# A change to a kernel

A Trainium2 kernel in Tile. Each change is traced through the code before it is run; then its result is given, and at the end why.

## The inputs

From the reference program:

~~~python
D_MODEL = 1024
BATCH = 1
SEQ = 512
DEPTH = 2
N_MEM = 256
NORM_EPS = 1e-6
NEG_INF = -1e30
ATTN_BLOCK = 128
LRU_WIDTH = 1024
LRU_BLOCKS = 16
LRU_BLOCK_DIM = LRU_WIDTH // LRU_BLOCKS
CONV_WIDTH = 4
LRU_C = 8.0
LRU_A_MIN = 0.9
LRU_A_MAX = 0.999
DIL_GROUPS = ((128, 1), (512, 4), (2048, 16))
DIL_HEADS = 4
DIL_HEAD_DIM = 128
DIL_WIDTH = DIL_HEADS * DIL_HEAD_DIM
DIL_QKV = len(DIL_GROUPS) * DIL_WIDTH
MEM_HEADS = 4
MEM_HEAD_DIM = 64
MEM_WIDTH = MEM_HEADS * MEM_HEAD_DIM
NSA_HEADS = 16
NSA_KV_GROUPS = 2
NSA_HEADS_PER_GROUP = NSA_HEADS // NSA_KV_GROUPS
NSA_HEAD_DIM = 64
NSA_WIDTH = NSA_HEADS * NSA_HEAD_DIM
NSA_KV = NSA_KV_GROUPS * NSA_HEAD_DIM
CMP_BLOCK = 32
CMP_STRIDE = 16
SLC_BLOCK = 64
SLC_TOP_N = 8
WIN_SIZE = 512
PHI_HIDDEN = 256
SEL_FORCE = 1e6
N_EVEN = (DEPTH + 1) // 2
N_ODD = DEPTH // 2
HAWK_IN_SPLITS = (LRU_WIDTH, LRU_WIDTH, DIL_QKV, DIL_QKV, DIL_QKV, DIL_WIDTH, MEM_WIDTH, MEM_WIDTH)
HAWK_IN = sum(HAWK_IN_SPLITS)
MEM_LEN = 256
def setup_inputs(seed=0):
    out = dict(first_inputs(seed))
    for name, value in second_inputs(seed + 1).items():
        if name != "x":
            out[name + "_2"] = value
    return out
def setup_inputs(seed=0):
    import zlib
    import numpy as np
    out = dict(_drawn_inputs(seed))
    spreads = {}
    factors = {'hawk_norm': 5.693,
     'hawk_gate_a_b': 8.0,
     'hawk_gate_x_b': 8.0,
     'hawk_mem_norm': 8.0,
     'nsa_norm': 7.273,
     'nsa_pe_k': 8.0,
     'nsa_pe_v': 2.949,
     'nsa_mem_norm': 8.0,
     'mem_2': 3.609,
     'lambda_q1_2': 4.649,
     'lambda_k1_2': 4.924,
     'lambda_q2_2': 8.0,
     'lambda_k2_2': 6.804,
     'diff_subln_g_2': 38.924,
     'w_mem_kv_2': 3.529,
     'w_br_mem_2': 3.528,
     'router_bias_2': 6.895}
    for name, (base, spread) in spreads.items():
        noise = np.random.default_rng([zlib.crc32(name.encode()), seed]).standard_normal(out[name].shape)
        drawn = base * np.exp(spread * noise) if base else spread * noise
        out[name] = __import__('jax').numpy.asarray(drawn.astype(out[name].dtype))
    for name, factor in factors.items():
        out[name] = (out[name] * factor).astype(out[name].dtype)
    return out
~~~

## The kernel

This version passes the check below. Parts that the changes do not touch are left out, as marked.

~~~python
import math
from contextlib import ExitStack, contextmanager, nullcontext
import concourse.bass as bass
import concourse.tile as tile
from concourse import mybir
from concourse.masks import make_identity
F32 = mybir.dt.float32
F32R = mybir.dt.float32r
BF16 = mybir.dt.bfloat16
I32 = mybir.dt.int32
AF = mybir.ActivationFunctionType
OP = mybir.AluOpType
# ... lines 13 to 15 left out
P = 128
T = 512
D = 1024
# ... lines 19 to 36 left out
T2 = (26, 29, 45, 26)
def slopes(n):
    return [float(2.0 ** (-8.0 * (i + 1) / n)) for i in range(n)]
class K:
    def __init__(self, tc, I, es):
        self.tc, self.nc, self.I = tc, tc.nc, I
        pool = lambda name, bufs=1, **kw: es.enter_context(tc.tile_pool(name=name, bufs=bufs, **kw))
        self.cp = pool("const")
        self.wp = pool("work")
        self.dp = pool("dram", space=DRAM)
        self.n = self.m = 0
# ... lines 48 to 54 stand in the diff
        with pool("e") as self.eh, pool("") as self.ph, pool("p", space=PSUM) as self.pp:
            yield
        self.eh, self.ph, self.pp, self.bufs = old
    def t2(self, dt=F32, name="t"):
# ... lines 59 to 66 stand in the diff
    def x2(self):
        return [self.t2(F32, "x") for _ in range(2)]
    def keep(self, shape, dt=F32, name="k"):
        return self.wp.tile([P] + list(shape), dt, name=name, tag=name, bufs=1)
    def small(self, shape, dt=F32, name="s", bufs=3):
        return self.ph.tile([P] + list(shape), dt, name=name, tag=name, bufs=bufs)
    def pj(self, name="pj"):
        return self.pp.tile([P, 512], F32, name=name, tag="pj", bufs=self.bufs["pj"])
    def ps(self, name="ps"):
        return self.pp.tile([P, 512], F32, name=name, tag="ps", bufs=self.bufs["ps"])
    def pt(self, name="pt"):
        return self.pp.tile([P, 512], F32, name=name, tag="pt", bufs=self.bufs["pt"])
    def po(self, name="po"):
        return self.pp.tile([P, 512], F32, name=name, tag="po", bufs=self.bufs["po"])
# ... lines 81 to 89 left out
    def after(self, marks):
        with self.tc.issue_after(marks[0].ins), self.tc.issue_after(marks[1].ins):
            yield
# ... lines 93 to 105 left out
    def behind(self):
        if self.last:
            self.last[1] -= 1
            with self.tc.issue_after(self.last[0].ins):
                yield self.nc.scalar
            if not self.last[1]:
                self.last = None
        else:
            yield self.nc.sync
    def chunk(self, pieces, kt=4):
        raw = self.wp.tile([P, 4, 256], F32, name="wr", tag="wr", bufs=4)
        wh = self.wp.tile([P, 4, 256], F32R, name="wh", tag="wh", bufs=3)
        wl = self.wp.tile([P, 4, 256], F32R, name="wl", tag="wl", bufs=3)
        c = 0
        eng = self.nc.gpsimd if self.last else self.nc.vector
# ... lines 121 to 125 left out
        with self.after(self.hold) if self.hold else nullcontext():
# ... lines 127 to 141 left out
    def mm3(self, ps, a, b, first, last):
        mm = self.nc.tensor.matmul
        mm(ps, a[0], b[0], start=first, stop=False)
        mm(ps, a[0], b[1], start=False, stop=False)
        mm(ps, a[1], b[0], start=False, stop=last)
    def fm(self, w, x, n=512, cols=2):
        for j in range(cols):
            ps = self.pj()
# ... lines 150 to 152 left out
            yield ps
# ... lines 154 to 167 left out
    def rsqrt(self, y, v, n):
# ... lines 169 to 174 left out
        for _ in range(3):
# ... lines 176 to 181 left out
    def rms(self, xs, q=None, eps=1e-6):
        nc = self.nc
        n = len(xs)
        s = self.small([4, 2], name="rms")
        q = q or self.t2(F32, "sq")
        for a, x in enumerate(xs):
            for h in range(2):
                sq = nc.scalar.activation(q, x[h], AF.Square, accum_out=s[:, h, a:a + 1])
        nc.vector.tensor_tensor(s[:, 2, :n], s[:, 0, :n], s[:, 1, :n], op=OP.add)
        nc.vector.tensor_scalar(s[:, 2, :n], s[:, 2, :n], 1.0 / D, eps, op0=OP.mult, op1=OP.add)
        self.rsqrt(s[:, 3, :n], s[:, 2, :n], n)
        d = self.small([2, P], name="diag", bufs=2)
        for a in range(n):
            dg = nc.vector.tensor_scalar(d[:, a], self.ident, s[:, 3, a:a + 1], None, op0=OP.mult)
        self.rms_end = [sq, dg]
        return s[:, 3], d
# ... lines 198 to 202 left out
    def features(self, xs, i0, out, g=None, b=None, diag=None):
        nc = self.nc
        c = slice(i0 * P, (i0 + 2) * P)
        for k in range(0, 8, 2):
            ps = self.pt()
            for u in range(2):
                f = (k + u) % 4 * P
                for a in range(2):
                    self.turn(ps[:, (2 * u + a) * P:(2 * u + a + 1) * P], xs[a][k // 4][:, f:f + P], diag and diag[a])
            for u in range(2):
                if len(out) < 8:
                    out.append(self.xt())
                h, l = [v[:, c] for v in out[k + u]]
                src = ps[:, u * 256:(u + 1) * 256]
                gk = 1.0 if g is None else g[:, k + u:k + u + 1]
                if b is not None:
                    t = self.t2(F32, "xb")[:, :256]
                    if u:
                        nc.vector.tensor_scalar(t, src, gk, b[:, k + u:k + u + 1], op0=OP.mult, op1=OP.add)
                    else:
                        nc.scalar.activation(t, src, AF.Identity, scale=gk, bias=b[:, k + u:k + u + 1])
                    self.hi(h, t)
                    self.lo(l, t, h)
                else:
                    self.hi(h, src, gk)
                    self.lo(l, src, h, gk)
# ... lines 229 to 233 left out
    def constants(self):
        nc, I, cp = self.nc, self.I, self.cp
        self.ident = cp.tile([P, P], F32, name="ident")
# ... lines 237 to 244 left out
        self.vec = {}
# ... lines 246 to 259 left out
        for r, src, n in srcs:
# ... lines 261 to 263 left out
            dst = cp.tile([P, n], F32, name=f"vec{len(self.vec)}")
            ps = self.pt()
            nc.tensor.transpose(ps[:, :n], src[:n], self.ident[:n, :n])
            nc.vector.tensor_copy(dst[:, :n], ps[:, :n])
            c = 0
            for name, a, m in r:
                self.vec[name, a // 8] = dst[:, c:c + m]
                c += m
            if r is rows[0]:
                yield
    def distances(self, causal):
        nc = self.nc
        t = self.ph.tile([P, 896], F32, name="pd")
# ... lines 277 to 285 left out
    def mem_x(self, name, gain, halves=None, pair=None):
        nc = self.nc
        def own():
            t = self.t2(F32R, "mx")
            return t[:, :256], t[:, 256:]
        pair = pair or own
        xs = []
        for i in range(2):
# ... lines 294 to 296 left out
            xs.append(m)
        diag = [None, None]
        if gain is not None:
            if self.mem_diag is None:
                self.mem_diag = self.ph.tile([P, 2, P], F32, name="memd")
                self.nc.gpsimd.tensor_copy(self.mem_diag, self.rms(xs, halves and halves()[0])[1])
            diag = [self.mem_diag[:, i] for i in range(2)]
        out = []
        for k in range(8):
# ... lines 306 to 308 left out
            h, l = pair()
# ... lines 310 to 312 left out
            out.append((h, l))
        return out
    def mem_kv(self, x, W, hd):
        nc = self.nc
        kw = 4 * hd
        khs, kls = [], []
        for c in range(0, kw, 256):
# ... lines 320 to 322 left out
            for j, ps in enumerate(self.fm(w, x, n=256)):
                if hd == 128:
# ... lines 325 to 333 left out
            if hd == 128:
                khs += h
                kls += l
        vs = [self.mk("mv") for _ in range(2)]
        for c in range(0, kw, 256):
            w = self.wcols(W, kw + c)
            ps = self.pj()
# ... lines 341 to 351 left out
    def qstack(self, ps, scale, n=512):
        out = []
        for a in range(2):
# ... lines 355 to 357 left out
            sc = scale[a] if isinstance(scale, list) else scale
            self.hi(hh, src, sc)
            self.lo(q[(1 - a) * 64:(2 - a) * 64, :n], src, hh, sc)
            out.append(q)
# ... lines 362 to 372 left out
    def softmax_neg(self, e, ps, bias, m, l, scale=1.0):
        nc = self.nc
        nc.vector.tensor_tensor_reduce(out=e, in0=ps, in1=bias, scale=scale, scalar=3e38, op0=OP.add, op1=OP.min,
                                       accum_out=m)
        nc.scalar.activation(e, e, AF.Exp, scale=-1.0, bias=m, accum_out=l)
# ... lines 378 to 384 stand in the diff
            for a in range(2):
                self.scores(ps[:, a * 256:(a + 1) * 256], q, kh[h], kl[h], i + a, 256)
            nc.vector.tensor_reduce(s[:, i:i + 2], ps.rearrange("p (a k) -> p a k", a=2), axis=AX.X, op=OP.max,
# ... lines 388 to 396 left out
        for j in range(2):
            pt = self.pt()
            for i in range(4):
                nc.tensor.transpose(pt[:, i * P:(i + 1) * P], e[:, i * 256 + j * P:i * 256 + (j + 1) * P], self.ident)
            t = self.t2(F32, "pT")
            nc.scalar.copy(t, pt)
            pts.append(t)
        for j in range(2):
            nc.tensor.matmul(po, vs[j][:, h * hd:(h + 1) * hd], pts[j], start=j == 0, stop=j == 1)
    def silu2(self, ps, n=512):
        nc = self.nc
        t = self.t2(F32, "sz")[:, :n]
        nc.scalar.activation(t, ps, AF.Tanh, scale=0.5)
        nc.vector.scalar_tensor_tensor(t, t, 1.0, ps, op0=OP.add, op1=OP.mult)
        return t
    def out_proj(self, y, W, k0, xs):
        nc = self.nc
        for c in range(0, D, 256):
            w = self.wcols(W, c, k0=k0, kt=len(y))
            for i in range(0, 4, 2):
                ps = self.pj()
# ... lines 418 to 421 left out
    def out_pairs(self, y, W, k0, xs, scale, after, each=None):
        nc = self.nc
        side = iter(())
        late = []
        for i in range(0, 4, 2):
            for c in range(0, D, 256):
                w = self.wcols(W, c, k0=k0, kt=len(y))
                ps = self.pj()
# ... lines 430 to 433 left out
                for step in late:
                    next(step, None)
                if each:
                    late = late[-1:] + [each(i, c)]
                next(side, None)
            if i:
                for _ in range(2):
                    for step in late:
                        next(step, None)
            side = after(i)
# ... lines 444 to 447 left out
    def dilated_masks(self):
        nc, cp = self.nc, self.ph
# ... lines 450 to 465 left out
    def hawk(self, x, after, prep, masks, rest):
        nc, I = self.nc, self.I
# ... lines 468 to 474 left out
        self.hold = None
        with self.after(start):
            mx = self.mem_x("mem", self.vec["hawk_mem_norm", 0], *prep)
        with self.after(end):
            for _ in rest:
                pass
# ... lines 481 to 483 left out
        kv = self.mem_kv(mx, I["hawk_w_mem_kv"][0], 64)
        yb += self.dilated(W, x, 1, sl, nscale, *masks)
        last = self.last_pe
        yb += self.mem_branch(x, W, 7168, kv, 64, 0.125)
        xs = [self.load_x(I["x"][0], i) for i in range(4)]
# ... lines 489 to 491 left out
        for name in ("hawk_gate_a_w", "hawk_gate_x_w"):
            t = self.et("gw")[:, :D].rearrange("p (c j) -> p c j", c=8)
# ... lines 494 to 497 left out
            gw.append(t)
        cw, cb = self.vec["hawk_conv_w", 0], self.vec["hawk_conv_b", 0]
        hb = self.ph.tile([P, 8], F32, name="hb")
        nc.vector.tensor_scalar(hb, self.vec["hawk_gate_x_b", 0], 0.5, None, op0=OP.mult)
        ya = []
        for c4 in range(0, 8, 2):
# ... lines 504 to 537 left out
            for c in range(c4, c4 + 2):
# ... lines 539 to 545 left out
                sz = self.silu2(pz)
                nc.vector.tensor_tensor(sz, sz, u, op=OP.mult)
                ya.append(self.split(sz, 0.5))
        mx = self.mem_x("mem", self.vec["nsa_mem_norm", 0], *prep)
        for _ in self.out_pairs(ya, I["hawk_w_out"][0], 0, xs, 1.0, lambda i: after(xs, i)):
            pass
        return mx
    def dilated(self, W, x, sp, sl, nscale, dx, d1, d2):
        nc = self.nc
        st = [self.small([4, 2, 2], name=f"st{g}") for g in range(3)]
        es = [[None] * 2 for _ in range(3)]
        for g in range(3):
            w = self.wcols(W, 2048 + g * 512 + sp * 256)
            qs, ks = [], []
# ... lines 560 to 576 left out
            for a in range(2):
                slope = sl[g * 4 + sp * 2 + a]
                bt = self.ph.tile([P, 384], F32, name="bt", tag="bt", bufs=2)
                if g == 0:
                    nc.scalar.activation(bt, dx, AF.Copy, scale=slope)
                    e = self.et("de")
                    for h in range(2):
                        ps = self.ps()
                        for b in range(2):
                            i = 2 * h + b
                            k0 = max(i - 1, 0) * P
                            nc.tensor.matmul(ps[:, b * 256:(b + 1) * 256], qs[a][:, i * P:(i + 1) * P],
# ... lines 589 to 594 left out
                else:
# ... lines 596 to 598 left out
                    for f in range(4):
                        o = slice(f * P, (f + 1) * P)
                        nc.tensor.matmul(ps[:, o], qs[a][:, o], ks[a][:, o], start=True, stop=True)
# ... lines 602 to 604 left out
                es[g][a] = e
# ... lines 606 to 610 left out
        for order in range(2):
# ... lines 612 to 628 left out
            wt.append(w)
        vt = []
        for g in range(3):
            v = [self.t2(F32, "dv").rearrange("p (i c) -> p i c", i=2) for _ in range(2)]
            w = self.wcols(W, 5120 + g * 512 + sp * 256)
            for i in range(0, 4, 2):
                ps = self.pj()
# ... lines 636 to 639 left out
            vt.append(v)
        zw = self.fm(self.wcols(W, 6656 + sp * 256), x)
        yb = []
        for a in range(2):
            pts = {}
            for g in range(3):
                n = 256 if g == 0 else P
                for i in range(4):
                    e = es[g][a][:, i * n:(i + 1) * n]
                    nc.vector.tensor_scalar(e, e, wt[min(g, 1)][:, i, g, a:a + 1], None, op0=OP.mult)
                for part in ((0, 1) if g == 0 else (0,)):
                    pt = self.pt()
                    for i in range(part, 4):
                        c = i * n + (P if (g == 0 and part == 0 and i) else 0)
                        nc.tensor.transpose(pt[:, i * P:(i + 1) * P], es[g][a][:, c:c + P], self.ident)
# ... lines 655 to 657 left out
            po = self.po()
            first = True
            for g in range(3):
                for i in range(4):
                    dst = po[:, i * P:(i + 1) * P] if g == 0 else po.rearrange("p (j f) -> p f j", f=4)[:, i]
                    for part in ((0, 1) if g == 0 and i else (0,)):
                        self.last_pe = nc.tensor.matmul(
                            dst, vt[g][(i - part) // 2][:, (i - part) % 2, a * P:(a + 1) * P], pts[g, part][:, i * P:(i + 1) * P],
                            start=first, stop=g == 2 and i == 3, skip_group_check=True)
                        first = False
            sz = self.silu2(next(zw))
            nc.vector.tensor_tensor(sz, sz, po, op=OP.mult)
            yb.append(self.split(sz, 0.5))
        return yb
    def mem_branch(self, x, W, c0, kv, hd, scale):
        nc = self.nc
        qs = []
        for ps in self.fm(self.wcols(W, c0), x):
            qs += self.qstack(ps, scale)
        zw = self.fm(self.wcols(W, c0 + 256), x)
        y = []
        for a in range(2):
            po = self.po()
            for b in range(2):
                self.mem_attn(qs[2 * a + b], kv, 64, 2 * a + b, po[b * 64:(b + 1) * 64], b)
            sz = self.silu2(next(zw))
            nc.vector.tensor_tensor(sz, sz, po, op=OP.mult)
            y.append(self.split(sz, 0.5))
        return y
    def compress_in(self, psk, psv):
        nc, I = self.nc, self.I
        X = []
        for name, ps in (("nsa_pe_k", psk), ("nsa_pe_v", psv)):
            xt = self.et("cx")[:, :D].rearrange("p (m g n) -> p m g n", m=16, g=2)
            nc.vector.memset(xt[:, :, :, 31:32], 0.0)
            pe = self.vec[name, 0]
# ... lines 694 to 696 left out
                                  ap=[list(ps[g * 64:(g + 1) * 64].ap[0]), [2, 16], [16, 31]])
                    nc.vector.tensor_tensor(xt[l * 64:(l + 1) * 64, :, g, :31], src,
                                            pe[l * 64:(l + 1) * 64, :, None].to_broadcast([64, 16, 31]), op=OP.add)
            X.append(xt)
# ... lines 701 to 707 stand in the diff
                raw = self.wp.tile([P, 4, 256], F32, name="wr", tag="wr", bufs=4)
                nc.sync.dma_start(raw, I[name][0][c * 512:(c + 1) * 512].rearrange("(k p) c -> p k c", p=P))
                w1[b] = raw
            for k in range(4):
                m = 4 * c + k
                for b in range(2):
                    nc.tensor.matmul(ph[b * 64:(b + 1) * 64, :256], X[b][:, m].rearrange("p g n -> p (g n)"),
                                     w1[b][:, k], start=m == 0, stop=m == 15)
            yield
        h = self.silu2(ph[:, :256], 256)
        pt = self.pt()
        for k in range(2):
            nc.tensor.transpose(pt[:, k * P:(k + 1) * P], h[:, k * P:(k + 1) * P], self.ident)
# ... lines 721 to 733 left out
        vm = []
        for g in range(2):
            v = self.small([2, 64], name=f"vm{g}")
# ... lines 737 to 739 left out
            vm.append(v)
        out.extend((pk, vm))
    def nsa(self, x, src, kv, after, prep):
        nc, I, cp = self.nc, self.I, self.ph
# ... lines 744 to 750 left out
        ksh = [self.ph.tile([P, 544], F32R, name="ksh", tag="xa", bufs=4) for _ in range(2)]
        ksl = [self.ph.tile([P, 544], F32R, name="ksl", tag="xa", bufs=4) for _ in range(2)]
        kwh = [self.rt("kwh", F32R) for _ in range(2)]
        kwl = [self.rt("kwl", F32R) for _ in range(2)]
        w = self.wcols([(W, 1280, 128), (W, 1536, 128)], 0)
        for b, ps in enumerate(self.fm(w, x)):
# ... lines 757 to 761 left out
        vt = [self.rt("nv").rearrange("p (a c) -> p a c", a=2) for _ in range(2)]
        for i in range(0, 4, 2):
            ps = self.pj()
            self.tm2(w, x, [lambda u, b=b: u[:, (i + b) * P:(i + b + 1) * P] for b in range(2)], ps)
            nc.scalar.copy(vt[i // 2], ps.rearrange("p (a c) -> p a c", a=2))
        G = cp.tile([P, 4, 48], F32, name="G")
        ps = next(self.fm(self.wcols(W, 1792, 128), x, cols=1))
        gl = self.t2(F32, "gl")
        nc.vector.tensor_copy(gl[:48], ps[:48])
        pt = self.pt()
        for i in range(4):
            nc.tensor.transpose(pt[:, i * 48:(i + 1) * 48], gl[:48, i * P:(i + 1) * P], self.ident[:48, :48])
# ... lines 774 to 783 left out
        next(steps)
        for _ in self.nsa_proj(x, W, 0, sl, side):
            next(steps, None)
        for _ in steps:
            pass
        pk, vm = cmp
        for g in range(2):
# ... lines 791 to 809 stand in the diff
        xs = [self.load_x(src, i) for i in range(4)]
        for _ in self.out_pairs(y, I["nsa_w_out"][0], 0, xs, 1.0, lambda i: after(xs, i)):
            pass
        return mx
    def nsa_proj(self, x, W, c, sl, out):
        qs, sz = [], []
        for j, ps in enumerate(self.fm(self.wcols(W, c * 256), x)):
            qs += self.qstack(ps, [-0.125 / sl[c * 4 + 2 * j + a] for a in range(2)])
            yield
        for ps in self.fm(self.wcols(W, 1840 + c * 256), x):
            sz.append(self.silu2(ps))
# ... lines 821 to 838 stand in the diff
            ps = self.ps()
            lo = 32 if i == 3 else 0
            m = max(256, 32 + n - lo)
            self.scores(ps[:, :m], q, ksh[g][:, lo:], ksl[g][:, lo:], i, m)
            self.softmax_neg(es[0][:, off[i]:off[i] + n], ps[:, 32 - lo:32 - lo + n], pd[:, b0:b0 + n],
# ... lines 844 to 851 left out
            self.softmax_neg(es[1][:, off[i]:off[i] + n], ps[:, :n], pd[:, b0:b0 + n],
# ... lines 853 to 857 left out
        for br in range(2):
            for i in range(4):
                e = es[br][:, off[i]:off[i] + (i + 1) * P]
                nc.vector.tensor_scalar(e, e, st[:, 1, br, i:i + 1], None, op0=OP.mult)
        if b:
            m = self.small([2, 4, 2], name="cm")
            nc.vector.tensor_reduce(m[:, 0], scv, axis=AX.X, op=OP.min)
            nc.vector.tensor_tensor(scv, scv, m[:, 0, :, :, None].to_broadcast([P, 4, 2, 32]), op=OP.subtract)
            for u in range(2):
                nc.scalar.activation(scv[:, :, u], scv[:, :, u], AF.Exp, scale=-sl[h - 1 + u])
            nc.vector.tensor_reduce(m[:, 1], scv, axis=AX.X, op=OP.add)
# ... lines 869 to 913 stand in the diff
        pos = p.tile([P, 4], I32, name="pos")
        nc.sync.dma_start(pos, self.I["positions_2"][0].rearrange("(i p) -> p i", p=P))
        tmp = self.rt("rc")
# ... lines 917 to 924 left out
        for which, quarter in ((0, 0.25), (2, 0.0)):
            r = trig[:, which]
# ... lines 927 to 973 left out
    def diff_proj(self, x, W, c, out):
        nc = self.nc
        def tok(w, ip):
            ps = self.pj()
# ... lines 978 to 981 left out
        for ip in range(2):
            t = [self.t2(F32, "kr") for _ in range(2)]
            self.rope(tok(w, ip), ip, t)
            kr += t
            yield
        w = self.wcols(W, c * 256)
        for ip in range(2):
            t = self.t2(F32, "qr")
            self.rope(tok(w, ip), ip, [t])
            qr.append(t)
            if ip == 0:
                ks = []
                for hh in range(4):
                    pt = self.pt()
                    for i in range(4):
                        nc.tensor.transpose(pt[:, i * P:(i + 1) * P], kr[i][:, hh * P:(hh + 1) * P], self.ident)
                    ks.append(self.split(pt, 1.0, "k"))
            yield
        w = self.wcols(W, 2048 + c * 256)
        vt, qs = [], []
        for ip in range(2):
# ... lines 1003 to 1005 left out
            vt.append(v.rearrange("p (b c) -> p b c", b=2))
            if ip == 0:
                for pair in range(2):
                    pt = self.pt()
                    for i in range(4):
                        nc.tensor.transpose(pt[:, i * P:(i + 1) * P],
                                            qr[i // 2][:, (i % 2) * 256 + pair * P:(i % 2) * 256 + (pair + 1) * P], self.ident)
                    qs += self.qstack(pt, -0.125)
            else:
                out.append((qs, ks, vt))
            yield
    def diff_head(self, l, b, qkv, gs, ya):
        nc = self.nc
        off = (0, 128, 384, 768)
        qs, ks, vt = qkv
        st = self.small([2, 2, 4], name="dst")
        es = [self.et("be") for _ in range(2)]
        for i in range(4):
            n = (i + 1) * P
            m = max(256, n)
            for u in range(2):
                ps = self.ps()
                kh, kl = ks[2 * b + u]
                self.scores(ps[:, :m], qs[2 * b + u], kh, kl, i, m)
                self.softmax_neg(es[u][:, off[i]:off[i] + n], ps[:, :n], self.cm[:, 384 - i * P:384 - i * P + n],
# ... lines 1031 to 1039 left out
        po = self.po()
        late = []
        for grp in ((0,), (1, 3), (2,), ()):
# ... lines 1043 to 1053 left out
            late = [(j, i, t[:, o * P:(o + 1) * P]) for o, (j, i) in enumerate(pairs)]
        ss = self.small([2, 4], name="ss")
        on = self.t2(F32, "on")
# ... lines 1057 to 1064 left out
        yield
        pt = self.pt()
        for i in range(4):
            nc.tensor.transpose(pt[:, i * P:(i + 1) * P], on[:, i * P:(i + 1) * P], self.ident)
        t = self.t2(F32, "yt")
        self.hi(t, pt, gs)
        ya.append(t)
    def diff_attn(self, l, x, W, fill):
        gs = self.small([1], name="gs", bufs=1)
        self.nc.vector.tensor_scalar(gs, self.vec["diff_subln_g_2", 0][:, l:l + 1], 1.0 - self.lam_init[l], None, op0=OP.mult)
        ya, qkv = [], []
        for _ in self.diff_proj(x, W, 0, qkv):
            pass
        for c in range(4):
            side = self.diff_proj(x, W, c + 1, qkv) if c < 3 else fill
            heads = [self.diff_head(l, b, qkv[c], gs, ya) for b in range(2)]
            for step in ORDER:
                if step < 2:
                    next(heads[step], None)
                else:
                    next(side, None)
        return ya
    def conv_branch(self, l, x, W):
        nc = self.nc
        cw = self.vec["conv_w_2", 0][:, l * 12:(l + 1) * 12]
        y = []
        for c in range(2):
            us = []
            for ps in self.fm(self.wcols(W, 4096 + c * 256), x):
                u = self.t2(F32, "cu")
                nc.scalar.copy(u, ps)
                us.append(u)
            vs = []
            for j, ps in enumerate(self.fm(self.wcols(W, 3584 + c * 256), x)):
                z = self.et("cz")[:, :544]
# ... lines 1100 to 1107 left out
                vs.append(v)
            for j, ps in enumerate(self.fm(self.wcols(W, 3072 + c * 256), x)):
                nc.vector.tensor_tensor(vs[j], vs[j], ps, op=OP.mult)
                y.append(self.split(vs[j]))
        return y
    def mem_branch2(self, kv, x, W):
        y = []
        for c in range(2):
            qs = [self.split(ps, float(128 ** -0.5), "q") for ps in self.fm(self.wcols(W, 4608 + c * 256), x)]
            for a in range(2):
                po = self.po()
                self.mem_attn(qs[a], kv, 128, 2 * c + a, po, 0)
                y.append(self.split(po))
        return y
    def gated(self, y, wb, gates, m):
        nc = self.nc
        for c in range(4):
            ts = gates(c)
            for j, ps in enumerate(self.fm(self.wcols(wb, c * 256, kt=len(y)), y)):
                t = ts[j]
                nc.vector.scalar_tensor_tensor(t, t, 1.0, ps, op0=OP.add, op1=OP.mult)
                if len(m) <= 2 * c + j:
                    m.append(t)
                else:
                    nc.vector.tensor_tensor(m[2 * c + j], m[2 * c + j], t, op=OP.add)
    def gates(self, b, c, x, W, ts):
        for ps in self.fm(self.wcols(W, 5120 + b * D + c * 256), x):
            t = self.t2(F32, "gt")
            self.nc.scalar.activation(t, ps, AF.Tanh, scale=0.5)
            ts.append(t)
            yield ts
    def gate_fill(self, x, W, ts):
        for c in range(4):
            yield from self.gates(0, c, x, W, ts)
# ... lines 1142 to 1171 left out
    def bcast(self, ap, l=0, q=None):
        ts, q = [], q or self.nc.sync
        for h in range(2):
            t = self.t2(F32, "bc")
            q.dma_start(t, bass.AP(tensor=ap.tensor, offset=ap.offset + l * D + h * 512, ap=[[0, P], [1, 512]]))
            ts.append(t)
        return ts
    def block(self, l, x, src, kv, finish):
        nc, I = self.nc, self.I
# ... lines 1181 to 1187 stand in the diff
            ya = self.diff_attn(l, x, W, fill)
            for _ in fill:
                pass
            yc = self.conv_branch(l, x, W)
# ... lines 1192 to 1202 left out
            if l == 0:
                mx = self.mem_x("mem_2", None, lambda: halves(self.et("mld")[:, :D]))
            sc = self.keep([4, 16], name="rsc")
            side = self.out_pairs(mg, I["w_out_2"][l], 0, xs, ALPHA, lambda i: self.after_mix(l, xs, i, gb, pl, sc, x1),
                           lambda i, c: self.logits(l, xs, pl, i, c))
            next(side)
            next(side)
            rt = self.route(sc)
            for _ in side:
                pass
            kv = self.mem_kv(mx, I["w_mem_kv_2"][1], 128) if l == 0 else None
        with self.phase(f"moe{l}", t2=T2[3], pj=5, ps=0, pt=3, po=0):
            st = [(f, i, self.ln_stats(f[i:i + 2], 1e-5 / ALPHA ** 2)) for i, f in self.moe(l, x1, rt)]
            with self.tc.issue_after(self.last[0].ins):
                gb = [self.bcast(I[n], l, nc.scalar) for n in ("ln2_g_2", "ln2_b_2")]
            for f, i, s in st:
                finish(f, i, s, gb, vec("ln2_g_2"), vec("ln2_b_2"))
        return kv
    def after_mix(self, l, xs, i0, gb, pl, sc, x1):
# ... lines 1222 to 1229 left out
        yield
        c = slice(i0, i0 + 2)
        tt(sc[:, c], pl[:, i0 * 16:(i0 + 2) * 16].rearrange("p (i e) -> p i e", i=2), bc(st[:, 1]), op=OP.mult)
        tt(sc[:, c], sc[:, c], u, op=OP.add)
        yield
        late = i0 > 0
        for a in range(2):
# ... lines 1237 to 1239 left out
            for v in range(2):
                eng = AFFINE[late][a][v]
                with self.tc.issue_after(self.ranked.ins) if late else nullcontext():
                    getattr(nc, eng[0]).tensor_tensor(t[v], x[v], gb[0][v], op=OP.mult)
                    getattr(nc, eng[1]).tensor_tensor(t[v], t[v], gb[1][v], op=OP.add)
            h, lo = [self.wp.tile([P, D], F32R, name="x1", tag="xt", bufs=8) for _ in range(2)]
            x1[i0 + a] = h, lo
            for v in range(2):
                o = slice(v * 512, (v + 1) * 512)
                self.hi(h[:, o], t[v])
                with self.tc.issue_after(self.routed.ins) if late else nullcontext():
                    self.lo(lo[:, o], t[v], h[:, o])
    def moe_constants(self):
# ... lines 1253 to 1276 left out
        for l in range(2):
            for j, name in enumerate(("ln1_g_2", "ln1_b_2")):
                v = self.vec[name, 0][:, l * 8:(l + 1) * 8, None].to_broadcast([P, 8, 16])
# ... lines 1280 to 1295 left out
    def first_max(self, v, oh, t, mx):
        nc = self.nc
        bc = lambda u: u[:, :, None].to_broadcast([P, 4, 16])
        nc.vector.tensor_reduce(mx, v, axis=AX.X, op=OP.max)
        nc.vector.tensor_tensor(t, v, bc(mx), op=OP.is_equal)
# ... lines 1301 to 1306 left out
        pt = self.pt()
# ... lines 1308 to 1383 left out
        tt(a, oh2, sc, op=OP.mult)
# ... lines 1385 to 1393 left out
        slot = self.small([4, 2], I32, name="rslot", bufs=1)
# ... lines 1395 to 1404 left out
                raw = self.wp.tile([P, 2, 512], F32, name="wr", tag="wr", bufs=4)
# ... lines 1406 to 1416 left out
                wh = self.wp.tile([P, 2, 512], F32R, name="wh", tag="wh", bufs=3)
# ... lines 1418 to 1425 left out
    def f4(self, dt=F32R, name="f4"):
        return self.ph.tile([P, D], dt, name=name, tag="f4", bufs=6)
# ... lines 1428 to 1455 left out
        pt = self.pt()
# ... lines 1457 to 1468 left out
    def moe(self, l, xs, rt):
        nc, I, tc = self.nc, self.I, self.tc
        oh1, oh2, sc, slotf, rank, ovi = rt
# ... lines 1472 to 1494 left out
        for e in range(16):
# ... lines 1496 to 1505 left out
            if e == 13:
                after = self.last_pe
# ... lines 1508 to 1519 left out
        pt = self.pt()
# ... lines 1521 to 1536 left out
        for i in range(4):
            for j in range(2):
                g = self.eh.tile([P, D], F32, name="yg", tag="mr", bufs=RAW[0]) if j else self.f4(F32, "yg")
                nc.gpsimd.indirect_dma_start(out=g, out_offset=None, in_=self.yd,
                                             in_offset=bass.IndirectOffsetOnAxis(ap=slot[:, i, j:j + 1], axis=0))
                gs.append(g)
# ... lines 1543 to 1549 left out
        def combine(p, h):
            for i in range(p, p + 2):
                ps = self.pj()
# ... lines 1553 to 1559 left out
        for c in range(2):
            py = self.pj()
# ... lines 1562 to 1571 left out
            last = nc.scalar.activation(h, py, AF.Identity, bias=0.0, scale=ws)
            self.lo(lo, py, h, ws)
            y.append((h, lo))
        self.last = [last, 4]
        combine(0, 1)
        yield 0, f
# ... lines 1578 to 1582 left out
        self.last = [last, 4]
        yield 2, f
    def softplus_neg(self):
        nc = self.nc
        lam = self.vec["hawk_lambda", 0]
        s = self.ph.tile([P, 5, 8], F32, name="sp")
# ... lines 1589 to 1604 left out
def body(tc, I, out, stop=None):
    with ExitStack() as es:
        k = K(tc, I, es)
        nc = k.nc
        mid = [k.dp.tile([T, D], F32, name=f"mid{i}") for i in range(3)]
        vec = lambda name: k.vec[name, 0]
        def feed(xs, x, gain, i):
            r, d = k.rms(xs[i:i + 2])
            yield r
            k.features(xs[i:i + 2], i, x, gain, None, [d[:, 0], d[:, 1]])
            yield r
        def after_hawk(x):
            def after(xs, i):
                for a in range(2):
                    k.put(out[0] if stop == "hawk" else mid[0], i + a, xs[i + a])
                return feed(xs, x, vec("nsa_norm"), i)
            return after
        def after_nsa(x):
            def after(xs, i):
                if stop in ("nsa", "nsa1"):
                    for a in range(2):
                        k.put(out[0], i + a, xs[i + a])
                    return
                for r in feed(xs, x, vec("final_norm"), i):
                    yield
                for a in range(2):
                    t = xs[i + a]
                    for h in range(2):
                        nc.vector.scalar_tensor_tensor(t[h], t[h], r[:, a:a + 1], fg[h], op0=OP.mult, op1=OP.mult)
                    k.put(mid[1], i + a, t)
            return after
        def between(x):
            def after(f, i, st, gb, g, b):
                for a in range(2):
                    k.normal(f[i + a], st, a, True)
                k.features(f[i:i + 2], i, x, g, b)
                for a in range(2):
                    k.affine(f[i + a], f[i + a], gb, nc.gpsimd, nc.gpsimd)
                    k.put(out[0] if stop == "ln1" else mid[2], i + a, f[i + a])
            return after
# ... lines 1645 to 1650 left out
                else:
                    k.normal_affine(t, t, st, a, gb)
                k.put(out[0], i + a, t)
        src = mid[0]
# ... lines 1655 to 1661 stand in the diff
                    pass
                k.moe_constants()
                k.rope_tables()
                if stop == "first1":
                    k.clear_slots()
                for i in range(0, 4, 2):
                    d = k.rms(xs[i:i + 2])[1]
                    k.features(xs[i:i + 2], i, x, vec("nsa_norm") if stop == "nsa1" else None, None,
                               [d[:, 0], d[:, 1]] if stop == "nsa1" else None)
                if stop == "nsa1":
                    kv = k.mem_kv(k.mem_x("mem", vec("nsa_mem_norm")), I["nsa_w_mem_kv"][0], 64)
# ... lines 1673 to 1687 stand in the diff
                    t = k.rt("mx", F32R)
                    return t[:, :256], t[:, 256:]
                mx = k.hawk(x, after_hawk(x2), (half, pair), masks, rest)
                if stop == "hawk":
                    return
                kv = k.mem_kv(mx, I["nsa_w_mem_kv"][0], 64)
                x = x2
# ... lines 1695 to 1708 stand in the diff
                mx = k.nsa(x, src, kv, after_nsa(x2), lambda: k.mem_x("mem_2", None, half, pair))
                if stop in ("nsa", "nsa1"):
                    return
                kv = k.mem_kv(mx, I["w_mem_kv_2"][0], 128)
# ... lines 1713 to 1726 left out
    arrays, I = {}, {}
# ... lines 1728 to 1730 left out
        I[name] = nc.dram_tensor("in_" + name, a.shape, mybir.dt.from_np(a.dtype), kind="ExternalInput").ap()
# ... lines 1732 to 1736 left out
~~~

## The check

Each version is built for the chip and then run in the instruction-level simulator with its race detector on. The run must end, and the outputs must be finite and agree with the reference within bounds. A version can fail by a data race, a semaphore race, a deadlock, NaN or inf, wrong values, a read of memory that it has not written, or a refusal by the build. The simulator fills memory that was never written with NaN and refuses most reads of bytes that still belong to an earlier tile. Tile gives a tile its slot at its first write; tiles of one tag take their slots in the order in which the code first writes them, while other ready work may be reordered; a deadlock over slots is found when the kernel is built.

## Change 1, to the kernel above

~~~diff
--- before.py
+++ after.py
@@ -48,7 +48,7 @@
         self.split_end, self.hold = [None, None], None
         self.later, self.last, self.mem_diag = [], None, None
     @contextmanager
-    def phase(self, name, t2, e=0, r=0, pj=3, ps=2, pt=2, po=1):
+    def phase(self, name, t2, e=(), r=0, pj=3, ps=2, pt=2, po=1):
         old = [getattr(self, a, None) for a in ("eh", "ph", "pp", "bufs")]
         self.bufs = {"t2": t2, "e": e, "r": r, "pj": pj, "ps": ps, "pt": pt, "po": po}
         pool = lambda n, **kw: self.tc.tile_pool(name=name + n, bufs=1, reuse_waits="tile", **kw)
@@ -59,8 +59,8 @@
         return self.ph.tile([P, 512], dt, name=name, tag="t2", bufs=self.bufs["t2"])
     def rt(self, name="r", dt=F32):
         return self.ph.tile([P, 512], dt, name=name, tag="r", bufs=self.bufs["r"])
-    def et(self, name="e", dt=F32):
-        return self.eh.tile([P, 1280], dt, name=name, tag="e", bufs=self.bufs["e"])
+    def et(self, name="e", dt=F32, u=0):
+        return self.eh.tile([P, 1280], dt, name=name, tag=f"e{u}", bufs=self.bufs["e"][u])
     def xt(self):
         t = self.wp.tile([P, 2, 512], F32R, name="x", tag="xt", bufs=8)
         return t[:, 0], t[:, 1]
@@ -378,7 +378,7 @@
     def mem_attn(self, q, kv, hd, h, po, half):
         nc = self.nc
         kh, kl, vs = kv
-        e = self.et("em")
+        e = self.et("em", u=len(self.bufs["e"]) - 1)
         s = self.small([12], name="ms")
         for i in range(0, 4, 2):
             ps = self.ps()
@@ -701,7 +701,7 @@
         return X
     def compress(self, X, out):
         nc, I = self.nc, self.I
-        ph = self.pj()
+        ph = self.po()
         w1 = {}
         for c in range(4):
             for b, name in enumerate(("nsa_phi_k_w1", "nsa_phi_v_w1")):
@@ -791,19 +791,18 @@
             self.hi(ksh[g][:, :32], pk[:, g * 32:(g + 1) * 32])
             self.lo(ksl[g][:, :32], pk[:, g * 32:(g + 1) * 32], ksh[g][:, :32])
         env = ksh, ksl, kwh, kwl, vt, vm, pd, cd, Gv, sl
-        yf, late = [], None
+        yf, done = [], []
         for c in range(4):
             qs, sz = side.pop()
             pair = {}
             nxt = self.nsa_proj(x, W, c + 1, sl, side) if c < 3 else iter(())
             for a in range(4):
-                head = self.nsa_head(c, a, qs[a], sz, pair, env, yf)
-                next(head)
+                head = self.nsa_head(c, a, qs[a], sz, pair, env)
                 next(nxt, None)
-                if late:
-                    next(late, None)
-                late = head
-        next(late, None)
+                self.nsa_values(done[-2:], env, yf)
+                done.append(head)
+        for n in (2, 1):
+            self.nsa_values(done[-2:] if n == 2 else [done[-1], None], env, yf)
         y = self.mem_branch(x, W, 2864, kv, 64, 0.125)
         y = [self.split(t, 0.5) for t in yf] + y
         mx = prep()
@@ -821,18 +820,18 @@
             if len(sz) == 2:
                 out.append((qs, sz))
             yield
-    def nsa_head(self, c, a, q, sz, pair, env, yf):
+    def nsa_head(self, c, a, q, sz, pair, env):
         nc = self.nc
         ksh, ksl, kwh, kwl, vt, vm, pd, cd, Gv, sl = env
         off = (0, 128, 384, 768)
         g, h, b = c // 2, c * 4 + a, a % 2
         if b == 0:
-            pair["sc"] = self.t2(F32, "sc")
+            pair.update(sc=self.t2(F32, "sc"), sz=sz[a // 2], po=self.po())
             nc.gpsimd.memset(pair["sc"].rearrange("p (i h n) -> p i h n", i=4, h=4)[:, :, 2:], 0.0)
         sc = pair["sc"]
         scv = sc.rearrange("p (i h n) -> p i h n", i=4, h=4)[:, :, :2]
         st = self.small([2, 2, 4], name="nst")
-        es = [self.et("ne") for _ in range(2)]
+        es = [self.et("ne", u=u) for u in range(2)]
         for i in range(4):
             n = (i + 1) * P
             b0 = 384 - i * P
@@ -869,45 +868,53 @@
             nc.vector.reciprocal(m[:, 1], m[:, 1])
             nc.vector.tensor_tensor(m[:, 1], m[:, 1], Gv[:, 0, h - 1:h + 1].rearrange("p h i -> p i h"), op=OP.mult)
             nc.vector.tensor_tensor(scv, scv, m[:, 1, :, :, None].to_broadcast([P, 4, 2, 32]), op=OP.mult)
-        yield
-        if b == 0:
-            pair["po"] = self.po()
-        po = pair["po"]
-        def values(br, grp, t):
-            o = 0
-            for j in grp:
-                n = (4 - j) * P
-                v = vt[j // 2][:, j % 2, br * P + g * 64:br * P + (g + 1) * 64]
-                nc.tensor.matmul(po[b * 64:(b + 1) * 64, j * P:], v, t[:, o:o + n], start=br == 0 and j == 0, stop=False)
-                o += n
+        return g, b, es, dict(pair)
+    def nsa_values(self, heads, env, yf):
+        nc = self.nc
+        vt, vm = env[4:6]
+        off = (0, 128, 384, 768)
+        heads = [(br, *hd) for br, hd in zip((1, 0), heads if len(heads) == 2 else [None] + heads) if hd]
+        def values(late):
+            for n in range(len(late[0][2])):
+                for (br, g, b, es, pair), t, grp in late:
+                    o = sum(4 - j for j in grp[:n]) * P
+                    j = grp[n]
+                    v = vt[j // 2][:, j % 2, br * P + g * 64:br * P + (g + 1) * 64]
+                    nc.tensor.matmul(pair["po"][b * 64:(b + 1) * 64, j * P:], v, t[:, o:o + (4 - j) * P],
+                                     start=br == 0 and j == 0, stop=False)
         late = None
-        for br in range(2):
-            for grp in ((0,), (1, 3), (2,)):
+        for grp in ((0,), (1, 3), (2,)):
+            new = []
+            for head in heads:
+                es = head[3][head[0]]
                 pt = self.pt()
                 o = 0
                 for j in grp:
                     for i in range(j, 4):
-                        nc.tensor.transpose(pt[:, o:o + P], es[br][:, off[i] + j * P:off[i] + (j + 1) * P], self.ident)
+                        nc.tensor.transpose(pt[:, o:o + P], es[:, off[i] + j * P:off[i] + (j + 1) * P], self.ident)
                         o += P
                 t = self.t2(F32, "pT")
                 nc.scalar.copy(t[:, :o], pt[:, :o])
-                if late:
-                    values(*late)
-                late = br, grp, t
-        if b:
+                new.append((head, t, grp))
+            if late:
+                values(late)
+            late = new
+        last = heads[0] if heads and heads[0][0] and heads[0][2] else None
+        if last:
             pt = self.pt()
             for i in range(4):
-                nc.tensor.transpose(pt[:, i * P:(i + 1) * P], sc[:, i * P:(i + 1) * P], self.ident)
+                nc.tensor.transpose(pt[:, i * P:(i + 1) * P], last[4]["sc"][:, i * P:(i + 1) * P], self.ident)
             ptc = self.t2(F32, "ptc")
             nc.scalar.copy(ptc, pt)
-        values(*late)
-        if b == 0:
-            return
-        for u in range(2):
-            nc.tensor.matmul(po[u * 64:(u + 1) * 64], vm[g][:, u], ptc, start=False, stop=True)
-        t = sz[a // 2]
-        nc.vector.tensor_tensor(t, t, po, op=OP.mult)
-        yf.append(t)
+        if heads:
+            values(late)
+        if last:
+            g, pair = last[1], last[4]
+            for u in range(2):
+                nc.tensor.matmul(pair["po"][u * 64:(u + 1) * 64], vm[g][:, u], ptc, start=False, stop=True)
+            t = pair["sz"]
+            nc.vector.tensor_tensor(t, t, pair["po"], op=OP.mult)
+            yf.append(t)
     def rope_tables(self):
         nc, cp = self.nc, self.cp
         p = self.ph
@@ -1181,7 +1188,7 @@
         W = I["w_in_2"][l]
         halves = lambda t: [t[:, :512], t[:, 512:]]
         vec = lambda name: self.vec[name, 0][:, l * 8:(l + 1) * 8]
-        with self.phase(f"mix{l}", t2=T2[2], e=4):
+        with self.phase(f"mix{l}", t2=T2[2], e=(4,)):
             self.cm = self.distances(True)
             ts = []
             fill = self.gate_fill(x, W, ts)
@@ -1655,7 +1662,7 @@
         x = []
         if stop and stop.endswith("1"):
             src = I["hawk_out"][0]
-            with k.phase("pre", t2=34, e=2, r=8):
+            with k.phase("pre", t2=34, e=(2,), r=8):
                 xs = [k.load_x(src, i) for i in range(4)]
                 k.split(xs[0][0])
                 for _ in k.constants():
@@ -1673,15 +1680,16 @@
                 else:
                     kv = k.mem_kv(k.mem_x("mem_2", None), I["w_mem_kv_2"][0], 128)
         else:
-            with k.phase("hawk", t2=T2[0], e=4, r=11):
+            with k.phase("hawk", t2=T2[0], e=(4,), r=11):
                 rest = k.constants()
                 next(rest)
                 xs = [k.load_x(I["x"][0], i) for i in range(4)]
                 masks = k.dilated_masks()
                 for i in range(0, 4, 2):
-                    for _ in feed(xs, x, vec("hawk_norm"), i):
-                        pass
-                k.hold = k.rms_end
+                    with k.after(k.rms_end) if i else nullcontext():
+                        r, d = k.rms(xs[i:i + 2])
+                    k.hold = [k.rms_end[0], (k.hold or k.rms_end)[1]]
+                    k.features(xs[i:i + 2], i, x, vec("hawk_norm"), None, [d[:, 0], d[:, 1]])
                 x2 = []
                 half = lambda: [k.rt("ml") for _ in range(2)]
                 def pair():
@@ -1695,14 +1703,14 @@
         if stop == "first1":
             src1 = src
         else:
-            with k.phase("nsa", t2=T2[1], e=5, r=6):
+            with k.phase("nsa", t2=T2[1], e=(2, 3), r=6, pj=2, po=2):
                 fg = k.bcast(I["final_norm"])
                 x2 = []
                 half = lambda: [k.rt("ml") for _ in range(2)]
-                held = []
+                held, which = [], iter((0, 1, 0, 1))
                 def pair():
                     if not held:
-                        t = k.et("mx", F32R)
+                        t = k.et("mx", F32R, next(which))
                         held.extend([t[:, 512:1024], t[:, :512]])
                     t = held.pop()
                     return t[:, :256], t[:, 256:]
~~~

### Trace

**Step 1. The hunks in order.**
- `phase`: the default `e=0` becomes `e=()`, a tuple of slot counts.
- `et`: gains `u`. The tag becomes `f"e{u}"` with `bufs["e"][u]` slots of 1280 fp32 (5120 bytes).
- `mem_attn`: `em` moves to the last e-tag.
- `compress`: the accumulator `ph` moves from tag `pj` to tag `po`.
- `nsa` loop: heads go into `done`. `nsa_values` gets the last two heads, and two calls follow the loop.
- `nsa_head`: becomes a plain function. `pair` also holds `sz` and `po`, and `es[u]` uses tag `e{u}`.
- `nsa_values`: new. It does transposes, copies and value matmuls for two heads at once, then the `vm` matmul.
- `mix`, `pre`, `hawk`: tuple `e`.
- `hawk` inlines `feed`, adds an `issue_after` around the second `rms`, and builds `hold` piecewise.
- `nsa` phase: `e=(2, 3), pj=2, po=2`. `pair()` picks tags 0, 1, 0, 1.

**Step 2. Do all `et` callers find a slot count?** Default `u=0` serves `de`, `gw`, `cx`, `be`, `cz` and `mld`, in phases with `(4,)` or `(2, 3)`. `mem_attn` computes `len(self.bufs["e"]) - 1`, which is 0 in hawk and mix and 1 in nsa. The moe phase has `e=()`, but its printed lines take `self.eh.tile(... tag="mr")` directly. The nsa e-tags still sum to five slots of 5120 bytes, so the space is unchanged.

**Step 3. PSUM totals for nsa.** `pj=2`, `ps=2`, `pt=2`, `po=2` make eight one-bank tiles. The Trainium skill's page on PSUM gives eight banks per partition, so this fits exactly.

**Step 4. Can two `pj` slots starve?** `fm` takes one `pj` per column and the consumer reads it before the generator resumes. `compress_in(psk, psv)` reads two at once, which is exactly two, and the earlier `pj` tiles already have their readers in the code before them. The long-lived `ph` was the third `pj` user and now sits in `po`. `out_pairs` takes one per trip. Lines 721 to 733 and 774 to 783 are left out. The printed uses need at most two.

**Step 5. Selection of heads, by hand.**
- Trip 0: `done[-2:]` is `[]`, so the list becomes `[None]`, and the `if hd` filter leaves `[]`. `new` is empty, `late` is falsy, `last` is None, and `if heads` skips `values`. Nothing is emitted.
- Trip 1: `done` is `[h0]`, giving `[None, h0]`, then `(0, *h0)`. This is branch 0 of h0.
- Trip 2: `[h0, h1]` gives `(1, *h0)` and `(0, *h1)`.
- Trip 15: branch 1 of h13 and branch 0 of h14.
- After the loop, `n=2` gives branch 1 of h14 and branch 0 of h15. `n=1` passes `[h15, None]`, whose length is 2, giving `(1, *h15)`.

Each of the 16 heads gets both branches once, branch 0 first.

**Step 6. Are two `e0` and three `e1` slots enough?** Tag `e0` holds branch 0. When head k+2 writes `es[0]`, the live ones are k and k+1, and branch 0 of k was transposed in the call after head k+1. Two slots therefore suffice, since the releasing reads precede the new write in the code. Tag `e1`: branch 1 of k is read after head k+2 is emitted, so k, k+1 and k+2 are live. Head k+3 writes after that read. Three slots suffice.

The two `cx` tiles take both `e0` slots during `compress`, whose steps are drained by `for _ in steps` before the first head. `em` in `mem_branch` comes after the final `nsa_values`.

**Step 7. `po` lifetime.** `self.po()` is called at each even head, but the slot is taken at the first matmul. Pair p is first written by branch 0 of head 2p, in the call after head 2p+1. It is last used in the call handling branch 1 of head 2p+1 and branch 0 of head 2p+2, where pair p+1 is also open: two slots. Pair p+2 is first written two calls later, after `nc.vector.tensor_tensor(t, t, pair["po"], op=OP.mult)` of pair p. The first-write order is `ph`, pair 0, pair 1 and so on, so no tile waits on a later one.

**Step 8. Does interleaving spoil accumulation?** For an odd trailing head both entries share one bank: head 2p's branch 1 writes partitions 0–63 and head 2p+1's branch 0 writes 64–127. The latter's start matmul clears written-bits. The skill's PSUM page limits this clear to the 32-partition quadrants written, here quadrants 2 and 3, so head 2p's sums stay. The start matmul is `j == 0`, covering all 512 columns, and group `(0,)` is the first to reach `values`. The old code already had head 2p's group unclosed when head 2p+1 started.

**Step 9. Indices in `values`.** For group `(1, 3)`, n=0 gives o=0 and width 384; n=1 gives o=384 and width 128. The transposes fill the same order: three blocks, then one. `head[3][head[0]]` is `es[br]` in the tuple `(br, g, b, es, pair)`, and `env[4:6]` is `vt, vm`. All names agree.

**Step 10. The compressed part.** `last` needs `heads[0][0]` (branch 1) and `heads[0][2]` (b=1), hence every odd head once. `last[4]["sc"]` is from `dict(pair)`, a copy, so the next `pair.update` cannot replace it. `sc` is finished in the `if b:` block of the same head. The two `vm` matmuls follow the last `values(late)` and precede the multiply. `pair["sz"]` is `sz[a // 2]`, and `side.pop()` returns a list appended at `len(sz) == 2`, so both entries exist. `yf` receives eight tiles in pair order.

**Step 11. `t2` pressure, 29 slots.** Around c=2, a=1: `fg` 2, `sz` 6, query stacks about 6 (if they are `t2`; lines 355–357 are left out), `sc` 2, `pT` 4 (two waiting, two new). That is about 20. At a=3: 2 + 8 + 4 + 2 + 4 = 20. The change adds about two `pT` over the old code, well under 29. `nst` and `cm` are not read by the deferred part, so three slots stay enough.

**Step 12. `pair()` for `mem_2`.** Eight calls draw four tiles, two in `e0` and two in `e1`, all live until `mem_kv`. That fills `e0` (2 of 2) and two of three in `e1`, after all heads and `em` have been traced. `iter((0, 1, 0, 1))` is consumed exactly.

**Step 13. The hawk edges.** With i=0, `nullcontext()` is taken and `hold` is `[sq0, dg0]`. With i=2 the second `rms` is traced behind `sq0` and `dg0`, both earlier, and `hold` becomes `[sq1, dg0]`. Each edge points from a later traced instruction to an earlier one on the same engine, so no cycle arises. `hold` is read in `chunk`, also later. Data dependencies remain tracked by Tile. Diagonal tiles have two slots for two trips, and the arguments to `features` equal those in `feed`.

**Step 14. Weighing.** No printed line leads to a fault. The riskiest access is the two-pair use of `po` with interleaved start flags. It is closed by `po=2`, by the quadrant split `b * 64`, and by the `done[-2:]` schedule. Remaining doubt lies in left-out lines that may use `pj` or `et`. The forecast is a pass.

Verdict before the run: it passes the check (chance of passing: 86 in 100).

### Result

The version passed the check.

## Why change 1 passed

A near version deadlocked:

~~~text
DeadlockException: Deadlock detected!
Tile mx_8358 (needed by I-8359, InstTensorCopy from kernel.py::85) is waiting for a slot of tag 'e0' of pool 'nsae' (bufs=2); all of that tag's slots are held by mx_8336, mx_8347.
Tile pt_8366 (needed by I-8367, InstMatmult from kernel.py::200) is waiting for a slot of tag 'pt' (without tag= or offset=, a tile's tag is its name) of pool 'nsap' (bufs=2); all of that tag's slots are held by pt_8355, pt_8361.
Tile pj_9269 (needed by I-9270, InstMatmult from kernel.py::144) is waiting for a slot of tag 'pj' (without tag= or offset=, a tile's tag is its name) of pool 'nsap' (bufs=2); all of that tag's slots are held by pj_9201, pj_9228.
[cut]
~~~

From that version to this one:

~~~diff
--- before.py
+++ after.py
@@ -702,5 +702,5 @@
     def compress(self, X, out):
         nc, I = self.nc, self.I
-        ph = self.pj()
+        ph = self.po()
         w1 = {}
         for c in range(4):
@@ -1708,8 +1708,8 @@
                 x2 = []
                 half = lambda: [k.rt("ml") for _ in range(2)]
-                held = []
+                held, which = [], iter((0, 1, 0, 1))
                 def pair():
                     if not held:
-                        t = k.et("mx", F32R)
+                        t = k.et("mx", F32R, next(which))
                         held.extend([t[:, 512:1024], t[:, :512]])
                     t = held.pop()
~~~

The easiest break was the `mem_2` staging in `nsa`. `mem_x` calls `pair()` eight times, each `k.et("mx", ...)` tile serves two calls, so four tiles are needed. `out.append((h, l))` keeps all four alive until the later `mem_kv`, so none can be released during `mem_x`.

With `e=(2, 3)`, `iter((0, 1, 0, 1))` puts two tiles in `e0` (two slots) and two in `e1` (three slots). The near version left `u=0` for every tile. Its message shows `mx_8358` waiting for `e0`, with both slots held by `mx_8336` and `mx_8347`: the third tile, as counted. The `pt` wait and the later `pj` wait are likely consequences of that stall. The cut message does not show the chain. `compress` is drained before the heads, so its accumulator is unlikely to hold a `pj` slot there; a version with only one of the two edits was not run.

The rule comes from the code and the message: tiles of one tag that live together must not exceed its slots. The other risk, interleaved heads, is met by reading branch 0 one head later and branch 1 two heads later, which needs two `e0`, three `e1` and two `po` slots, and by `b * 64`: the PSUM page confines a start's clearing to the quadrants written.

The trace in hindsight. Step 12 decided it: eight calls, four tiles, two in each tag, with two and three slots. Steps 5 to 8 reach the right counts: sixteen heads, each branch once; two live pairs in `po`; start flags in disjoint quadrants. One premise in step 6 is wrong: when head k+2 writes `es[0]`, branch 0 of k has already been read by the call after head k+1, so of the earlier heads only k+1 is still live; the count of two slots stands. Step 4 rested partly on left-out lines around `compress_in` and `steps`, and step 11 on an estimate of `t2` tiles whose query stacks are not printed. The pass settles that the build finds no deadlock over `pj` or `t2` slots; it settles nothing about the chip.

To carry over. When one pool tag is split into several with fewer slots each, recount for every remaining caller how many of its tiles are alive at once, including a staging helper that keeps all its tiles until a later consumer.
